# A change to a kernel

A Trainium2 kernel in raw Bass. Each change is traced through the code before it is run; then its result is given, and at the end why.

## The inputs

From the reference program:

~~~python
D_MODEL = 1024
BATCH = 1
SEQ = 256
DEPTH = 2
CTX_LEN = 256
GRID_W = 64
N_HEADS = 8
HEAD_DIM = 64
ATT_W = N_HEADS * HEAD_DIM
WIN_ROWS = 8
WIN_COLS = 16
HY_W = 512
HY_ORDER = 2
HY_SHORT = 3
HY_EMB = 33
HY_BANDS = (HY_EMB - 1) // 2
HY_FILT = 64
HY_DECAY_TARGET = 1e-2
HY_FAST_PCT = 0.3
HY_SLOW_PCT = 1.5
HY_MAX_DECAY = math.log(HY_DECAY_TARGET) / HY_FAST_PCT
HY_MIN_DECAY = math.log(HY_DECAY_TARGET) / HY_SLOW_PCT
HY_DECAY_SHIFT = 0.05
PROJ_W = 3 * ATT_W + 3 * HY_W + 2 * D_MODEL
D_FF = 2816
N_EXPERTS = 8
TOP_K = 2
N_DENSE = (DEPTH + 1) // 2
N_MOE = DEPTH // 2
N_MOD = 6
EPS = 1e-6
kernel_name = "hybrid_na_hyena_moe_dit_block"
_drawn_inputs = setup_inputs
def setup_inputs(seed: int = 0) -> dict:
    key = jax.random.key(seed)
    ks = jax.random.split(key, 32)
    f32 = jnp.float32
    def nrm(k, shape, s):
        return s * jax.random.normal(k, shape, f32)
    D = D_MODEL
    return {
        'x': nrm(ks[0], (BATCH, SEQ, D), 1.0),
        'c': nrm(ks[1], (BATCH, D), 1.0),
        'ctx': nrm(ks[2], (BATCH, CTX_LEN, D), 1.0),
        'c_ctx': nrm(ks[3], (D,), 1.0),
        'w_mod': nrm(ks[4], (DEPTH, D, N_MOD * D), 0.5 * D ** -0.5),
        'b_mod': nrm(ks[5], (DEPTH, N_MOD * D), 0.02),
        'norm1_g': 1.0 + nrm(ks[6], (DEPTH, D), 0.02),
        'norm2_g': 1.0 + nrm(ks[7], (DEPTH, D), 0.02),
        'w_in': nrm(ks[8], (DEPTH, D, PROJ_W), D ** -0.5),
        'rpb': nrm(ks[9], (DEPTH, N_HEADS, 2 * WIN_ROWS - 1, 2 * WIN_COLS - 1), 0.1),
        'hy_conv_w': nrm(ks[10], (DEPTH, HY_SHORT, 3 * HY_W), HY_SHORT ** -0.5),
        'hy_conv_b': nrm(ks[11], (DEPTH, 3 * HY_W), 0.02),
        'hy_w1': nrm(ks[12], (DEPTH, HY_EMB, HY_FILT), HY_EMB ** -0.5),
        'hy_b1': nrm(ks[13], (DEPTH, HY_FILT), 0.1),
        'hy_w2': nrm(ks[14], (DEPTH, HY_FILT, HY_FILT), HY_FILT ** -0.5),
        'hy_b2': nrm(ks[15], (DEPTH, HY_FILT), 0.1),
        'hy_w3': nrm(ks[16], (DEPTH, HY_FILT, HY_ORDER * HY_W), 0.05 * HY_FILT ** -0.5),
        'hy_freq': 1.0 + nrm(ks[17], (DEPTH, 2, HY_FILT), 0.02),
        'hy_bias': nrm(ks[18], (DEPTH, HY_ORDER, HY_W), 0.5),
        'w_pa': nrm(ks[19], (DEPTH, ATT_W, D), ATT_W ** -0.5),
        'w_pb': nrm(ks[20], (DEPTH, HY_W, D), HY_W ** -0.5),
        'w_o': nrm(ks[21], (DEPTH, D, D), D ** -0.5),
        'ffn_w1': nrm(ks[22], (N_DENSE, D, D_FF), D ** -0.5),
        'ffn_w3': nrm(ks[23], (N_DENSE, D, D_FF), D ** -0.5),
        'ffn_w2': nrm(ks[24], (N_DENSE, D_FF, D), D_FF ** -0.5),
        'moe_router': nrm(ks[25], (N_MOE, D, N_EXPERTS), D ** -0.5),
        'moe_w1': nrm(ks[26], (N_MOE, N_EXPERTS, D, D_FF), D ** -0.5),
        'moe_w3': nrm(ks[27], (N_MOE, N_EXPERTS, D, D_FF), D ** -0.5),
        'moe_w2': nrm(ks[28], (N_MOE, N_EXPERTS, D_FF, D), D_FF ** -0.5),
        'final_g': 1.0 + nrm(ks[29], (D,), 0.02),
    }
def setup_inputs(seed=0):
    import zlib
    import numpy as np
    out = dict(_drawn_inputs(seed))
    spreads = {}
    factors = {'norm1_g': 6.966,
     'norm2_g': 15.917,
     'rpb': 48.185,
     'hy_conv_b': 8.0,
     'hy_b1': 3.435,
     'hy_b2': 2.899,
     'hy_freq': 8.0,
     'final_g': 8.87}
    for name, (base, spread) in spreads.items():
        noise = np.random.default_rng([zlib.crc32(name.encode()), seed]).standard_normal(out[name].shape)
        drawn = base * np.exp(spread * noise) if base else spread * noise
        out[name] = __import__('jax').numpy.asarray(drawn.astype(out[name].dtype))
    for name, factor in factors.items():
        out[name] = (out[name] * factor).astype(out[name].dtype)
    return out
~~~

## The kernel

This version passes the check below. Parts that the changes do not touch are left out, as marked.

~~~python
import math
from contextlib import ExitStack
import numpy as np
import concourse.bass as bass
from concourse import mybir
F32 = mybir.dt.float32
R32 = mybir.dt.float32r
U32 = mybir.dt.uint32
ALU = mybir.AluOpType
ACT = mybir.ActivationFunctionType
AX = mybir.AxisListType.X
P = 128
D = 1024
DK = D // P
L = 256
TOK = 2 * L
PROJ = 5120
ATT_W, HY_W = 512, 512
OFF_U, OFF_GA, OFF_GB = 1536, 3072, 4096
HEADS, HD = 8, 64
# ... lines 21 to 31 left out
SCALE = HD ** -0.5
# ... lines 33 to 49 left out
QK_AT = [{0: (0,), 1: (1,), 2: (2,), 3: (3,)}, {0: (0, 1), 1: (2, 3)}]
# ... lines 51 to 59 left out
FF_W = (256, 256, 192)
# ... lines 61 to 87 left out
def build(nc, t, out):
    base, n_units = unit_bases()
    top = ExitStack()
    with top:
        def sem(name):
            return top.enter_context(nc.semaphore(name))
# ... lines 94 to 127 left out
        sq = sb(top, "squares", [P, 2, TOK])
        act1 = sb(top, "filter_act", [P, L + 1])
        lone = sb(top, "lone_taps", [P, 8])
        PS = top.enter_context(nc.psum_tensor("psum", [P, 8, 512], F32))
        st = ExitStack()
        raw = sb(st, "raw_units", [P, 2, 2048])
        WH = sb(st, "units_hi", [P, 2, 2048], R32)
        WL = sb(st, "units_lo", [P, 2, 2048], R32)
# ... lines 136 to 185 left out
        QK = place("qk", 84, [P, 8, TOK])
# ... lines 187 to 189 left out
        S = place("scores", 75, [P, 2, TOK])
# ... lines 191 to 194 left out
        ON = place("att_out", 64, [P, ATT_W])
        OAH = place("att_out_hi", 8, [P, 4, TOK], R32)
        OAL = place("att_out_lo", 16, [P, 4, TOK], R32)
        MH = place("merged_hi", 51, [P, DK, TOK], R32)
        ML = place("merged_lo", 67, [P, DK, TOK], R32)
        part = place("hyena_part", 28, [P, DK, TOK])
# ... lines 201 to 258 left out
        unit_done = sem("unit_done")
        evac = sem("evac")
        dve_chain = sem("dve_chain")
# ... lines 262 to 276 left out
        y_hi, y_lo = sem("y_hi"), sem("y_lo")
        y_sw, y_fold, y_odd, y_lone = sem("y_swapped"), sem("y_fold"), sem("y_odd"), sem("y_lone")
        a_s, a_sc, a_ex, a_t, a_pt, a_o = (sem("a_" + s) for s in ("s", "sc", "ex", "t", "pt", "o"))
# ... lines 280 to 285 stand in the diff
        up_silu, up_mid, up_hi, up_lo = (sem("up_" + s) for s in ("silu", "mid", "hi", "lo"))
        out_done = sem("out_done")
        o_ready = sem("o_ready")
# ... lines 289 to 302 left out
        t_sq, t_sum, t_bias, t_root = (sem("t_" + s) for s in ("sq", "sum", "bias", "root"))
# ... lines 304 to 314 left out
        evb, n = [{}, {}], 0
# ... lines 316 to 354 left out
        def mod_rows_out(l, i):
            return PS[:, 6 if (l, i) == (1, MTRIPS - 1) else MODB, 0:BLK]
        def mod_turn_out(l, i):
# ... lines 358 to 363 stand in the diff
        @block.sync
        def _(sp):
            def load(u, s, dst, src):
# ... lines 367 to 377 left out
            for l in range(2):
# ... lines 379 to 415 left out
                for n in range(WO_U):
                    if n == 2 and l == 0:
                        sp.wait_ge(unit_done, b["wo"])
# ... lines 419 to 434 left out
            sp.wait_ge(unit_done, base[1]["wo"])
# ... lines 436 to 521 left out
        def _(act):
            A = nc.scalar.activation
# ... lines 524 to 575 left out
            att_n = att_q = 0
            for l in range(2):
                b = base[l]
                c0 = 0 if l == 0 else L
                if l == 0:
# ... lines 581 to 591 left out
                    A(svec[:, :, 0:2], cvec, ACT.Silu).then_inc(s_ready, 1)
# ... lines 593 to 617 left out
                for n in range(U_U):
                    u = b["u"] + n + 2
                    hi(u, n % 2, u // 2)
                    act.wait_ge(unit_done, b["u"] + n + 1)
                    for j in range(2):
                        m = 2 * n + j
                        A((UV, *UX)[m // 4][:, m % 4, c0:TOK], PS[:, 2 * (n % 2) + j, c0:TOK], ACT.Identity,
                          bias=cb[:, l, m:m + 1], scale=cw[:, l, 1, m:m + 1]).then_inc(c_ac, 1)
# ... lines 626 to 633 left out
                for o in range(2):
                    for s in range(l, 2):
# ... lines 636 to 643 left out
                        A(swapped[0:HALF, :], PS[HALF:BINS, 4, :], ACT.Copy)
                        A(swapped[HALF:BINS, :], PS[0:HALF, 4, :], ACT.Copy).then_inc(y_sw, 1)
                        act.wait_ge(y_fold, n + 1)
                        if n:
                            act.wait_ge(y_z, n)
                        for ch in range(4):
                            last = A(lone_part[:, ch, :], UV[:, ch, s * L + P:(s + 1) * L], ACT.Identity, scale=lone[:, 4 * o + ch:4 * o + ch + 1])
# ... lines 651 to 656 stand in the diff
                        A(odd[:], PS[:, 7, :].rearrange("p (c j) -> p c j", c=4), ACT.Copy).then_inc(y_odd, 1)
                        if o == 1:
                            act.wait_ge(y_z, n + 1)
                            A(OHH[:, :, s * L:(s + 1) * L], zt[:, :, :], ACT.Copy).then_inc(y_hi, 1)
                        for u in units[1:]:
# ... lines 662 to 664 left out
                act.wait_ge(unit_done, b["qkv"] + QKV_U)
                act.wait_ge(y_lo, l + 2)
                A(V[:, 2:4, :], PS[:, 2:4, :], ACT.Copy).then_inc(evac, 1)
                qkv_hi(5)
                steps = att_steps[l]
                per_pair = len(steps) // 4
                sig_at, half_at = per_pair * 6 // 8, per_pair * 4 // 8
                def probs_out(m):
                    n, width = att_n + m, TOK if steps[m][0] >= 2 else L
                    act.wait_ge(a_t, n + 1)
# ... lines 675 to 693 stand in the diff
                        A(S[:, n % 2, 0:width], S[:, n % 2, 0:width], ACT.Exp, bias=nmax[:, n % 32:n % 32 + 1],
                          accum_out=psums[:, n % 32:n % 32 + 1]).then_inc(a_ex, 1)
                    if 1 <= m <= len(steps):
                        probs_out(m - 1)
                    if r == 0 and 1 <= i <= 4:
                        merge_hi(2 * i + 1)
                    if r == half_at and i < 4:
                        gate_hi(b["merge"] + 2 * i + 2, 7 * l + i + 1, 0)
                    if r == sig_at and i < 4:
                        gate_hi(b["merge"] + 2 * i + 2, 7 * l + i + 1, 1)
                att_n += len(steps)
                for i in range(4):
                    u = b["merge"] + 8 + 2 * i
# ... lines 707 to 709 left out
                    else:
                        merge_hi(16)
                    act.wait_ge(unit_done, u + 1)
# ... lines 713 to 719 stand in the diff
                act.wait_ge(n_lo, items_before[2 * l + 1])
                root_table()
                for n in range(WO_U):
                    if l == 0 or n < 2:
                        hi(b["wo"] + n + 2, n % 2, b["wo"] // 2 + (n + 2) // 2)
                    act.wait_ge(evac, evb[l]["wo"] + n + 1)
# ... lines 726 to 728 left out
                if l == 0:
# ... lines 730 to 732 left out
                    A(srows[:], srows[:], ACT.Silu).then_inc(rows_ready, 1)
                    with act.Fori(0, NB) as i:
                        ahead_loop(b["up"], i, 2, 0)
                        act.wait_ge(unit_done, b["up"] + 2 * i + 1)
                        act.wait_ge(up_lo, i + 1)
                        A(sq[:, :, :], PS[:, 0:2, :], ACT.Silu).then_inc(up_silu, 1)
                        ahead_loop(b["up"], i, 2, 1)
                        act.wait_ge(up_mid, i + 2)
                        A(MDH[:, bass.ds(2 * i, 2), :], sq[:, :, :], ACT.Copy).then_inc(up_hi, 1)
                    act.wait_ge(up_lo, NB + 1)
                    root_table()
                    for m in range(DK):
# ... lines 745 to 747 left out
                        act.wait_ge(evac, evb[0]["down"] + m + 1)
                        norm_square(2, m)
                else:
                    act.wait_ge(unit_done, n_units)
                    norm_hi(3, SHIFT2, mo_h)
            def tokens_hi(hf):
                for c in range(2):
                    act.wait_ge(h_tr, 2 * hf + c + 1)
                    A(HTH[:, c, hf * 512:(hf + 1) * 512], PS[:, HTB[2 * hf + c], :], ACT.Copy).then_inc(h_ev, 1)
# ... lines 757 to 759 left out
            A(gt[:, :, 1:2], gt[:, :, 0:1], ACT.Exp).then_inc(r_ev, 1)
            def experts(g):
                def gathered(i):
                    for j in range(0, GATHER_STEPS[i], 2):
                        act.wait_ge(g_pe, gather_steps_before(g, i) + j + 1)
                        A(*gather_out(i, j), ACT.Copy).then_inc(g_act, 1)
                def silu(e, r):
# ... lines 767 to 770 left out
                    A(sil[:, :, 0:FF_W[r]], up_out(0, FF_W[r]), ACT.Silu).then_inc(e_silu, 1)
# ... lines 772 to 774 left out
                def high(e):
                    s = scatters_before(g, e)
                    for i, (a, b) in enumerate(PIECES):
# ... lines 778 to 780 left out
                        A(YH[0:CAP, a:b], YO[0:CAP, a:b], ACT.Copy).then_inc(y_high, 1)
                def tokens_turned():
                    for c in range(2):
                        act.wait_ge(x_pe, 2 * c + 1)
                        A(XT[:, c, 0:4 * P], PS[:, 6, :], ACT.Copy).then_inc(x_act, 1)
                    act.wait_ge(x_pe, 5)
                    A(gate_rows[:, 0:4 * P], PS[:, 6, :], ACT.Copy).then_inc(x_act, 1)
                def select_turned():
                    for q in range(4 if g else 1):
                        act.wait_ge(p_tr, 4 * g - 3 + q + 1 if g else 1)
                        if g:
                            A(selTs[0:CAP, 2 * q:2 * q + 2, :], PS[0:CAP, 6 + q % 2, :].rearrange("p (e t) -> p e t", e=2), ACT.Copy).then_inc(p_selT, 1)
# ... lines 793 to 835 left out
        def _(dve):
            V_ = nc.vector
            TT, TS, STT = V_.tensor_tensor, V_.tensor_scalar, V_.scalar_tensor_tensor
# ... lines 839 to 935 left out
            att_n = att_q = 0
            for l in range(2):
# ... lines 938 to 979 left out
                def folded(n):
# ... lines 981 to 983 left out
                    TT(fold[:, 1], up, down[:, :, ::-1], ALU.subtract).then_inc(y_fold, 1)
                for n in range(U_U):
                    if n == 2:
                        dve.wait_ge(evac, evb[l]["u"] + 2)
# ... lines 988 to 999 left out
                    last.then_inc(evac, 1)
# ... lines 1001 to 1009 left out
                dve.wait_ge(evac, evb[l]["qkv"])
                def qk_out(n):
                    dve.wait_ge(unit_done, b["qkv"] + n + 1)
                    first = c0 if n < 2 else 0
                    V_.tensor_copy(QK[:, 2 * n:2 * n + 2, first:TOK],
                                   PS[:, 2 * (n % 2):2 * (n % 2) + 2, first:TOK]).then_inc(evac, 1)
                for o in range(2):
                    for s in range(l, 2):
                        n = conv_items
                        units = QK_AT[l][n - 4 * l]
# ... lines 1020 to 1033 left out
                        TT(Y[:, 2, :], Y[:, 2, :], pt[:, 0, :], ALU.add).then_inc(y_y, 1)
# ... lines 1035 to 1042 left out
                        cols = slice(s * L, (s + 1) * L)
# ... lines 1044 to 1048 left out
                        link(TT(zt[:, :, 0:P], zt[:, :, 0:P], lone_part[:], ALU.add))
                        dst = zt[:, :, :] if o else UV[:, :, cols]
                        TT(dst, zt[:, :, :], UX[o][:, :, cols], ALU.mult).then_inc(y_z, 1)
                        if l and o == 0:
                            dve.wait_ge(y_z, n + 1)
                            folded(n + 1)
                        if o:
                            dve.wait_ge(y_hi, conv_c + 1)
# ... lines 1057 to 1063 stand in the diff
                def v_out(half):
                    dve.wait_ge(unit_done, b["qkv"] + QKV_U)
                    dve.wait_ge(y_lo, conv_c)
                    V_.tensor_copy(V[:, 2 * half:2 * half + 2, :], PS[:, 2 * half:2 * half + 2, :]).then_inc(evac, 1)
                def bias_masked(h):
                    TT(bias[:, h:h + 4, :], bias[:, h:h + 4, :], mask[:].unsqueeze(1).to_broadcast([P, 4, 6 * GRID]),
                       ALU.add).then_inc(a_bias, 1)
# ... lines 1071 to 1079 left out
                steps = att_steps[l]
                per_pair = len(steps) // 4
                half_at, low_at = per_pair * 4 // 8, per_pair - 1
                for m in range(len(steps) + 4):
                    if m < len(steps):
                        n, (qc, h) = att_n + m, steps[m]
                        width = TOK if qc >= 2 else L
# ... lines 1087 to 1096 stand in the diff
                    if m >= 2 and m - 2 < len(steps) and steps[m - 2][1] == HEADS - 1:
                        n = att_n + m - 2
                        dve.wait_ge(a_ex, n + 1)
                        r0 = (n + 1 - HEADS) % 32
                        link(V_.reciprocal(rsum[:, r0:r0 + HEADS], psums[:, r0:r0 + HEADS]))
                        V_.tensor_copy(rs[:].rearrange("p (h d) -> p h d", h=HEADS),
                                       rsum[:, r0:r0 + HEADS].unsqueeze(2).to_broadcast([P, HEADS, HD])).then_inc(a_rb, 1)
                    if m >= 3 and m - 3 < len(steps) and steps[m - 3][1] == HEADS - 1:
# ... lines 1105 to 1122 stand in the diff
                    if r == low_at and i < 4:
                        gate_lo(b["merge"] + 2 * i + 2, 7 * l + i + 1, 1)
                att_n += len(steps)
                for i in range(4):
                    u = b["merge"] + 8 + 2 * i
                    sg, bank = sgs[i % 2], 4 * (i % 2)
# ... lines 1129 to 1133 left out
                    dve.wait_ge(m_sig, 4 * l + i + 1)
                    dve.wait_ge(unit_done, u + 2)
                    link(STT(sg[:, :, c0:TOK], sg[:, :, c0:TOK], 1.0, PS[:, bank + 2:bank + 4, c0:TOK], ALU.add, ALU.mult))
                    TT(sg[:, :, c0:TOK], sg[:, :, c0:TOK], part[:, 2 * i:2 * i + 2, c0:TOK], ALU.add).then_inc(m_sum, 1)
                    merge_lo(8 + 2 * i + 3)
                    dve.wait_ge(m_hi, 4 * l + i + 1)
                    STT(ML[:, 2 * i:2 * i + 2, c0:TOK], sg[:, :, c0:TOK], 0.5, MH[:, 2 * i:2 * i + 2, c0:TOK].bitcast(F32),
                        ALU.mult, ALU.subtract).then_inc(m_lo, 1)
                for n in range(WO_U):
                    dve.wait_ge(unit_done, b["wo"] + n + 1)
                    for j in range(2):
                        for s in range(l, 2):
                            m = 2 * n + j
                            cols = slice(s * L, (s + 1) * L)
                            last = STT(X[:, m, cols], PS[:, 2 * (n % 2) + j, cols], mod[:, MCH * l + GATE1 * DK + m, s:s + 1],
                                       X[:, m, cols], ALU.mult, ALU.add)
                    last.then_inc(evac, 1)
# ... lines 1151 to 1153 left out
                if l == 0:
# ... lines 1155 to 1158 left out
                    with dve.Fori(0, NB) as i:
# ... lines 1160 to 1162 left out
                        dve.wait_ge(unit_done, b["up"] + 2 * i + 2)
                        TT(sq[:, :, :], sq[:, :, :], PS[:, 2:4, :], ALU.mult).then_inc(up_mid, 1)
                        dve.wait_ge(up_hi, i + 1)
                        TT(MDL[:, bass.ds(2 * i, 2), :], sq[:, :, :], MDH[:, bass.ds(2 * i, 2), :].bitcast(F32),
                           ALU.subtract).then_inc(up_lo, 1)
# ... lines 1168 to 1170 left out
                    for m in range(DK):
# ... lines 1172 to 1176 left out
                        dve.wait_ge(unit_done, b["down"] + 2 * m + 2)
                        for s in range(2):
                            cols = slice(s * L, (s + 1) * L)
                            last = STT(X[:, m, cols], PS[:, m % 2, cols], mod[:, GATE2 * DK + m, s:s + 1],
                                       X[:, m, cols], ALU.mult, ALU.add)
                        last.then_inc(evac, 1)
# ... lines 1183 to 1388 left out
        def _(pe):
            MM, TR = nc.tensor.matmul, nc.tensor.transpose
            def mm3(o, wh, wl, xh, xl, first, last):
                MM(o, wh, xh, start=first, stop=False)
                MM(o, wh, xl, start=False, stop=False)
                return MM(o, wl, xh, start=False, stop=last)
            def ready(u):
                pe.wait_ge(lo_done, u + 1)
            def cols(s, k, j):
                a = k * BLK + j * P
                return slice(a, a + P)
            def features(s, banks, c0, xh, xl, ks=range(DK), wk=None):
                for j in range(2):
                    for n, k in enumerate(ks):
                        w = n if wk is None else wk + n
                        last = mm3(PS[:, banks + j, c0:TOK], WH[:, s, cols(s, w, j)], WL[:, s, cols(s, w, j)],
                                   xh[:, k, c0:TOK], xl[:, k, c0:TOK], n == 0, n == len(ks) - 1)
                return last
# ... lines 1407 to 1472 left out
            def filter_spectra(l, first=0, end=8):
                for q in range(first, end):
                    bank = spectrum_bank(l, q)
# ... lines 1476 to 1524 left out
            att_n = att_q = 0
            for l in range(2):
# ... lines 1527 to 1535 left out
                def qk_half(n, j):
                    first = c0 if n < 2 else 0
                    if j == 0:
                        ready(b["qkv"] + n)
                        pe.wait_ge(evac, evb[l]["qkv"] + n - 1)
                    for k in range(DK):
                        last = mm3(PS[:, 2 * (n % 2) + j, first:TOK], WH[:, n % 2, cols(n % 2, k, j)], WL[:, n % 2, cols(n % 2, k, j)],
                                   HH[:, k, first:TOK], HL[:, k, first:TOK], k == 0, k == DK - 1)
                    if j == 1:
                        last.then_inc(unit_done, 1)
                pe.wait_ge(evac, evb[l]["u"] + 2)
                pe.wait_ge(n_lo, items_before[2 * l + 1])
                for o in range(2):
                    for s in range(l, 2):
                        n = conv_items
                        units = QK_AT[l][n - 4 * l]
# ... lines 1552 to 1562 left out
                        MM(PS[:, 6, :], dftf[:, 0:BINS], VT[:, 0, :], start=True, stop=True)
                        MM(PS[:, 7, :], dftf[:, BINS:2 * BINS], VT[:, 1, :], start=True, stop=True).then_inc(y_d, 1)
                        for c in range(2):
                            rows = slice(c * HALF, (c + 1) * HALF)
# ... lines 1567 to 1572 stand in the diff
                            for g in range(2):
                                MM(PS[:, 6 + g, of], Y[:, g, of], dfti[:, g, :], start=ch == 0, stop=False, skip_group_check=True)
                        for ch in range(4):
                            of = slice(ch * P, (ch + 1) * P)
                            for g in range(2):
                                rows = slice(g * HALF, (g + 1) * HALF)
# ... lines 1579 to 1585 stand in the diff
                    ready(b["qkv"] + n)
                    for tc in range(4):
                        if n == 4 and tc % 2 == 0:
                            pe.wait_ge(evac, evb[l]["qkv"] + 3 + tc // 2)
                        for q in range(4):
                            k = 4 * (n - 4) + q
                            w = slice(q * ATT_W, (q + 1) * ATT_W)
                            x_ = slice(tc * P, (tc + 1) * P)
                            MM(PS[:, tc, :], HH[:, k, x_], WH[:, n % 2, w], start=k == 0, stop=False)
                            MM(PS[:, tc, :], HL[:, k, x_], WH[:, n % 2, w], start=False, stop=False)
                            last = MM(PS[:, tc, :], HH[:, k, x_], WL[:, n % 2, w], start=False, stop=k == DK - 1)
                    last.then_inc(unit_done, 1)
                pe.wait_ge(y_z, conv_items)
# ... lines 1599 to 1611 stand in the diff
                    pe.wait_ge(a_ex, n + 1)
                    if n:
                        pe.wait_ge(a_pt, n)
                    pe.wait_ge(a_on, att_q)
                    for kc in range(4 if steps[m][0] >= 2 else 2):
                        last = TR(PS[:, 6, kc * P:(kc + 1) * P], S[:, n % 2, kc * P:(kc + 1) * P], ident)
                    last.then_inc(a_t, 1)
                def attend(m):
                    n, (qc, h) = att_n + m, steps[m]
                    pe.wait_ge(a_pt, n + 2)
                    if h == 0:
                        pe.wait_ge(a_on, att_q)
# ... lines 1624 to 1629 left out
                def sums_turn(turned):
                    pe.wait_ge(a_rb, att_q + 1)
                    pe.wait_ge(a_pt, att_n + turned)
# ... lines 1633 to 1635 left out
                def gate_b(t_):
# ... lines 1637 to 1640 left out
                    if r == 0:
                        pe.wait_ge(g_sig, 4 * l + i)
                        if i == 0:
                            pe.wait_ge(evac, evb[l]["merge"])
                    if r == (8 if i else 0):
                        ready(u)
                    if r == 16:
                        ready(u + 1)
                        pe.wait_ge(g_part, 4 * l + i)
# ... lines 1650 to 1660 stand in the diff
                    if r in (15, 23):
                        last.then_inc(unit_done, 1)
                def gate_a0(r):
                    if r == 0:
                        pe.wait_ge(half_lo, 7 * l + 4)
                        pe.wait_ge(g_sig, 4 * l + 4)
# ... lines 1667 to 1673 stand in the diff
                    if r == 15:
                        last.then_inc(unit_done, 1)
                def beside(m, third):
                    if m < len(steps):
                        for t_ in range(m * per_step + third * per_step // 3, m * per_step + (third + 1) * per_step // 3):
                            gate_b(t_)
                    else:
                        q = 3 * (m - len(steps)) + third
# ... lines 1682 to 1689 stand in the diff
                    if 1 <= m <= len(steps):
                        turn(m - 1)
                    beside(m, 1)
                    beside(m, 2)
                    if m >= 3 and steps[m - 3][1] == HEADS - 1:
# ... lines 1695 to 1701 stand in the diff
                        pe.wait_ge(half_lo, 7 * l + 4 + i)
                        if i >= 2:
                            pe.wait_ge(m_sig, 4 * l + i - 1)
                        for j in range(2):
                            if j:
                                ready(u)
                            for k in range(DK):
                                last = mm3(PS[:, bank + j, c0:TOK], WH[:, 0, cols(0, k, j)], WL[:, 0, cols(0, k, j)],
# ... lines 1710 to 1712 left out
                        last.then_inc(unit_done, 1)
                    ready(u + 1)
                    if i == 0:
# ... lines 1716 to 1722 stand in the diff
                    if n == 0:
                        for k in range(DK):
                            if k % 2 == 0:
                                pe.wait_ge(m_lo, 4 * l + 1 + k // 2)
                            for j in range(2):
                                last = mm3(PS[:, j, c0:TOK], WH[:, 0, cols(0, k, j)], WL[:, 0, cols(0, k, j)],
# ... lines 1729 to 1731 left out
                    last.then_inc(unit_done, 1)
# ... lines 1733 to 1735 left out
                if l == 0:
                    mod_units(0, LATE_TRIP)
                    ready(b["up"])
                    pe.wait_ge(evac, evb[0]["wo"] + WO_U)
                    streamed(1, 0).then_inc(unit_done, 1)
                    def up_second(i):
                        ready(b["up"] + 2 * i + 1)
                        pe.wait_ge(up_mid, i + 1)
                        features(1, 2, 0, HH, HL).then_inc(unit_done, 1)
                    up_second(0)
                    mod_turn(0, LATE_TRIP)
                    with pe.Fori(1, NB) as i:
                        ready(b["up"] + 2 * i)
                        pe.wait_ge(up_silu, i + 1)
                        features(0, 0, 0, HH, HL).then_inc(unit_done, 1)
                        up_second(i)
                    pe.wait_ge(up_silu, NB + 1)
                    for m in range(DK):
                        pe.wait_ge(evac, evb[l]["down"] + m - 1)
                        for s in range(2):
# ... lines 1756 to 1763 left out
                            last.then_inc(unit_done, 1)
# ... lines 1765 to 1784 left out
            MM(PS[:, 5, NE:2 * NE], ones[:], msk[:, 0, :], start=False, stop=True, skip_group_check=True).then_inc(r_rank, 1)
            MM(PS[:, 4, 0:NE], ones[:], msk[:, 0, :], start=True, stop=False)
            MM(PS[:, 4, 0:NE], ones[:], msk[:, 1, :], start=False, stop=True).then_inc(r_cnt, 1)
            pe.wait_ge(h_ev, 2)
            pe.wait_ge(h_lo, 2)
            def experts(g):
# ... lines 1791 to 1814 left out
                def up(e, kind, r):
                    n, m = unit_at(g, e, kind, r), ROUNDS * (NE * g + e) + r
                    w, bank = FF_W[r], (0, 2)[kind == "up3"]
# ... lines 1818 to 1957 left out
        self.eng, self.sem, self.n, self.i, self.per = eng, sem, 0, None, 0
# ... lines 1959 to 2002 left out
def kernel(**inputs):
# ... lines 2004 to 2014 left out
    def units(w, rows, cols):
# ... lines 2016 to 2065 left out
~~~

## The check

Each version is built for the chip and then run in the instruction-level simulator with its race detector on. The run must end, and the outputs must be finite and agree with the reference within bounds. A version can fail by a data race, a semaphore race, a deadlock, NaN or inf, wrong values, a read of memory that it has not written, or a refusal by the build. The simulator fills memory that was never written with NaN and refuses most reads of bytes that still belong to an earlier tile.

## Change 1, to the kernel above

~~~diff
--- before.py
+++ after.py
@@ -280,6 +280,7 @@
         a_on, a_ot, a_hi, a_lo = (sem("a_" + s) for s in ("on", "ot", "hi", "lo"))
         a_bias = sem("a_bias")
         a_rb = sem("a_rb")
+        a_on0, a_hi0, a_lo0 = (sem("a_" + s) for s in ("on_half", "hi_half", "lo_half"))
         g_sig, g_part = sem("gate_b_sig"), sem("gate_b_part")
         half_done, half_hi, half_lo = (sem("half_" + s) for s in ("done", "hi", "lo"))
         m_sig, m_sum, m_hi, m_lo = (sem("m_" + s) for s in ("sig", "sum", "hi", "lo"))
@@ -358,6 +359,12 @@
             return PS[:, 6, BLK:2 * BLK] if (l, i) == (1, MTRIPS - 1) else PS[:, MTB, 0:BLK]
         def up_out(bank, w):
             return PS[:, bank:bank + 2, :].rearrange("p b (r f) -> p (b r) f", f=BLK)[:, 0:ROUNDS, 0:w]
+        def att_gates(l):
+            return PS[:, 0, :].rearrange("p (j t) -> p j t", j=2) if l else PS[:, 0:2, :]
+        def att_proj(l):
+            return PS[:, 1, :].rearrange("p (j t) -> p j t", j=2) if l else PS[:, 2:4, :]
+        def score_bank(l, n):
+            return (4, 5, 2, 3)[n % 4] if l else 4 + n % 2
         def part_out(bank, r, w):
             return PS[:, bank + r // 2, r % 2 * BLK:r % 2 * BLK + w]
         block = top.enter_context(nc.Block())
@@ -651,6 +658,10 @@
                         last.then_inc(y_lone, 1)
                         units = QK_AT[l][n - 4 * l]
                         qkv_hi(units[0])
+                        if n == 3:
+                            act.wait_ge(unit_done, b["qkv"] + 4)
+                            act.wait_ge(evac, evb[0]["qkv"] + 3)
+                            A(QK[:, 6:8, :], PS[:, 2:4, :], ACT.Copy).then_inc(evac, 1)
                         act.wait_ge(y_i, n + 1)
                         if n:
                             act.wait_ge(y_z, n)
@@ -675,19 +686,26 @@
                     if n >= 4:
                         act.wait_ge(a_o, n // 2 - 1)
                     A(PTS[n // 2 % 2][:, n % 2, 0:width], PS[:, 6, 0:width], ACT.Copy).then_inc(a_pt, 1)
-                def heads_out(qc):
-                    act.wait_ge(a_on, att_q + 1)
-                    A(OAH[:, :, qc * P:(qc + 1) * P], ON[:].rearrange("p (c q) -> p c q", c=4),
-                      ACT.Copy).then_inc(a_hi, 1)
+                def heads_out(qc, last):
+                    def part(c):
+                        return A(OAH[:, c, qc * P:(qc + 1) * P], ON[:].rearrange("p (c q) -> p c q", c=4)[:, c], ACT.Copy)
+                    if last:
+                        act.wait_ge(a_on0, l + 1)
+                        part(slice(0, 2)).then_inc(a_hi0, 1)
+                        act.wait_ge(a_on, att_q + 1)
+                        part(slice(2, 4)).then_inc(a_hi, 1)
+                    else:
+                        act.wait_ge(a_on, att_q + 1)
+                        part(slice(0, 4)).then_inc(a_hi, 1)
                 for m in range(len(steps) + 4):
                     if m >= 4 and steps[m - 4][1] == HEADS - 1:
-                        heads_out(steps[m - 4][0])
+                        heads_out(steps[m - 4][0], m == len(steps) + 3)
                         att_q += 1
                     i, r = divmod(m, per_pair)
                     if r == sig_at and i < 4:
                         act.wait_ge(unit_done, b["merge"] + 2 * i + 1)
                         act.wait_ge(g_part, 4 * l + i)
-                        A(sq[:, :, c0:TOK], PS[:, 0:2, c0:TOK], ACT.Tanh, scale=0.5).then_inc(g_sig, 1)
+                        A(sq[:, :, c0:TOK], att_gates(l), ACT.Tanh, scale=0.5).then_inc(g_sig, 1)
                     if m < len(steps):
                         n, width = att_n + m, TOK if steps[m][0] >= 2 else L
                         act.wait_ge(a_sc, n + 1)
@@ -713,7 +731,7 @@
                     if i >= 2:
                         act.wait_ge(m_lo, 4 * l + i - 1)
                     sg, bank = sgs[i % 2], 4 * (i % 2)
-                    A(sg[:, :, c0:TOK], PS[:, bank:bank + 2, c0:TOK], ACT.Tanh, scale=0.5).then_inc(m_sig, 1)
+                    A(sg[:, :, c0:TOK], PS[:, bank:bank + 2, c0:TOK] if i else att_gates(l), ACT.Tanh, scale=0.5).then_inc(m_sig, 1)
                     merge_hi(8 + 2 * i + 3)
                     act.wait_ge(m_sum, 4 * l + i + 1)
                     A(MH[:, 2 * i:2 * i + 2, c0:TOK], sg[:, :, c0:TOK], ACT.Identity, scale=0.5).then_inc(m_hi, 1)
@@ -1057,7 +1075,8 @@
                             TT(OHL[:, :, cols], zt[:, :, :], OHH[:, :, cols].bitcast(F32), ALU.subtract).then_inc(y_lo, 1)
                             conv_c += 1
                         for u in units:
-                            qk_out(u)
+                            if (l, u) != (0, 3):
+                                qk_out(u)
                         for u in units[l:]:
                             lo(b["qkv"] + u + 2, u % 2)
                         conv_items += 1
@@ -1087,10 +1106,10 @@
                         dve.wait_ge(a_s, n + 1)
                         if n >= 2:
                             dve.wait_ge(a_t, n - 1)
-                        last = TS(S[:, n % 2, 0:L], PS[:, 4 + n % 2, 0:L], SCALE, None, ALU.mult)
+                        last = TS(S[:, n % 2, 0:L], PS[:, score_bank(l, n), 0:L], SCALE, None, ALU.mult)
                         if qc >= 2:
                             bs = bias[:, h, (3 - qc) * P:(3 - qc) * P + L]
-                            last = STT(S[:, n % 2, L:TOK], PS[:, 4 + n % 2, L:TOK], SCALE, bs, ALU.mult, ALU.add)
+                            last = STT(S[:, n % 2, L:TOK], PS[:, score_bank(l, n), L:TOK], SCALE, bs, ALU.mult, ALU.add)
                         link(last)
                         V_.tensor_reduce(nmax[:, n % 32:n % 32 + 1], S[:, n % 2, 0:width], AX, ALU.max,
                                          negate=True).then_inc(a_sc, 1)
@@ -1105,18 +1124,30 @@
                         dve.wait_ge(a_o, (att_n + m - 2) // 2)
                         link(V_.tensor_copy(ON[:], PS[:, 7, :]))
                         dve.wait_ge(a_ot, att_q + 1)
-                        TT(ON[:], ON[:], PS[:, 6, :], ALU.mult).then_inc(a_on, 1)
+                        if m == len(steps) + 2:
+                            TT(ON[:, 0:2 * P], ON[:, 0:2 * P], PS[:, 6, 0:2 * P], ALU.mult).then_inc(a_on0, 1)
+                            TT(ON[:, 2 * P:4 * P], ON[:, 2 * P:4 * P], PS[:, 6, 2 * P:4 * P], ALU.mult).then_inc(a_on, 1)
+                        else:
+                            TT(ON[:], ON[:], PS[:, 6, :], ALU.mult).then_inc(a_on, 1)
                     if m >= 4 and steps[m - 4][1] == HEADS - 1:
                         qc = steps[m - 4][0]
-                        dve.wait_ge(a_hi, att_q + 1)
-                        TT(OAL[:, :, qc * P:(qc + 1) * P], ON[:].rearrange("p (c q) -> p c q", c=4),
-                           OAH[:, :, qc * P:(qc + 1) * P].bitcast(F32), ALU.subtract).then_inc(a_lo, 1)
+                        def rest(c):
+                            return TT(OAL[:, c, qc * P:(qc + 1) * P], ON[:].rearrange("p (c q) -> p c q", c=4)[:, c],
+                                      OAH[:, c, qc * P:(qc + 1) * P].bitcast(F32), ALU.subtract)
+                        if m == len(steps) + 3:
+                            dve.wait_ge(a_hi0, l + 1)
+                            rest(slice(0, 2)).then_inc(a_lo0, 1)
+                            dve.wait_ge(a_hi, att_q + 1)
+                            rest(slice(2, 4)).then_inc(a_lo, 1)
+                        else:
+                            dve.wait_ge(a_hi, att_q + 1)
+                            rest(slice(0, 4)).then_inc(a_lo, 1)
                         att_q += 1
                     i, r = divmod(m, per_pair)
                     if r == 0 and 1 <= i <= 4:
                         dve.wait_ge(g_sig, 4 * l + i)
                         dve.wait_ge(unit_done, b["merge"] + 2 * i)
-                        STT(part[:, 2 * i - 2:2 * i, c0:TOK], sq[:, :, c0:TOK], 1.0, PS[:, 2:4, c0:TOK], ALU.add, ALU.mult).then_inc(g_part, 1)
+                        STT(part[:, 2 * i - 2:2 * i, c0:TOK], sq[:, :, c0:TOK], 1.0, att_proj(l), ALU.add, ALU.mult).then_inc(g_part, 1)
                         merge_lo(2 * i + 1)
                     if r == half_at and i < 4:
                         gate_lo(b["merge"] + 2 * i + 2, 7 * l + i + 1, 0)
@@ -1567,6 +1598,8 @@
                             last = MM(PS[rows, 4, :], dftf[:, 2 * BINS + c * HALF:2 * BINS + (c + 1) * HALF], VT[:, c, :], start=True, stop=True)
                         last.then_inc(y_d, 1)
                         qk_half(units[0], 1)
+                        if n == 4:
+                            qk_half(units[1], 0)
                         pe.wait_ge(y_y, n + 1)
                         for ch in range(4):
                             of = slice(ch * P, (ch + 1) * P)
@@ -1579,7 +1612,7 @@
                                 last = MM(PS[:, 6 + g, of], Y[rows, 2, of], dfti[rows, 2, :], start=False, stop=True, skip_group_check=True)
                         last.then_inc(y_i, 1)
                         for u in units[1:]:
-                            for j in range(2):
+                            for j in range(n == 4, 2):
                                 qk_half(u, j)
                         conv_items += 1
                 for n in range(4, QKV_U):
@@ -1599,13 +1632,15 @@
                 steps = att_steps[l]
                 per_step = 96 // len(steps)
                 def scores(m):
-                    if att_n + m:
+                    if l:
+                        pe.wait_ge(a_sc, att_n + max(0, m - 2))
+                    elif m:
                         pe.wait_ge(a_sc, att_n + m)
                     for n in (att_n + m, att_n + m + 1):
                         qc, h = steps[n - att_n]
                         r = slice(HD * (h % 2), HD * (h % 2) + HD)
                         width = TOK if qc >= 2 else L
-                        MM(PS[:, 4 + n % 2, 0:width], QK[r, h // 2, qc * P:(qc + 1) * P], QK[r, 4 + h // 2, 0:width],
+                        MM(PS[:, score_bank(l, n), 0:width], QK[r, h // 2, qc * P:(qc + 1) * P], QK[r, 4 + h // 2, 0:width],
                            start=True, stop=True).then_inc(a_s, 1)
                 def turn(m):
                     n = att_n + m
@@ -1650,11 +1685,11 @@
                         pe.wait_ge(y_lo, conv_items // 2)
                     if r < 16:
                         j, k = divmod(r, DK)
-                        last = mm3(PS[:, j, c0:TOK], WH[:, 0, cols(0, k, j)], WL[:, 0, cols(0, k, j)],
+                        last = mm3(att_gates(l)[:, j], WH[:, 0, cols(0, k, j)], WL[:, 0, cols(0, k, j)],
                                    HH[:, k, c0:TOK], HL[:, k, c0:TOK], k == 0, k == DK - 1)
                     else:
                         j, k = divmod(r - 16, 4)
-                        last = mm3(PS[:, 2 + j, c0:TOK], WH[:, 1, cols(1, k, j)], WL[:, 1, cols(1, k, j)],
+                        last = mm3(att_proj(l)[:, j], WH[:, 1, cols(1, k, j)], WL[:, 1, cols(1, k, j)],
                                    OHH[:, k, c0:TOK], OHL[:, k, c0:TOK], k == 0, k == 3)
                     if r == 7:
                         last.then_inc(half_done, 1)
@@ -1667,7 +1702,7 @@
                     if r == 8:
                         ready(b["merge"] + 8)
                     j, k = divmod(r, DK)
-                    last = mm3(PS[:, j, c0:TOK], WH[:, 0, cols(0, k, j)], WL[:, 0, cols(0, k, j)],
+                    last = mm3(att_gates(l)[:, j], WH[:, 0, cols(0, k, j)], WL[:, 0, cols(0, k, j)],
                                HH[:, k, c0:TOK], HL[:, k, c0:TOK], k == 0, k == DK - 1)
                     if r == 7:
                         last.then_inc(half_done, 1)
@@ -1682,8 +1717,12 @@
                         for r in range(q * 16 // 9, (q + 1) * 16 // 9):
                             gate_a0(r)
                 for m in range(len(steps) + 3):
-                    if m < len(steps) and m % 2 == 0:
-                        scores(m)
+                    if l and m == 0:
+                        scores(0)
+                        pe.wait_ge(evac, evb[l]["merge"])
+                    ahead = m + 2 * l
+                    if ahead < len(steps) and m % 2 == 0:
+                        scores(ahead)
                     if m >= 4 and m % 2 == 0:
                         attend(m - 4)
                     beside(m, 0)
@@ -1695,7 +1734,7 @@
                         sums_turn(min(m, len(steps)))
                         att_q += 1
                 att_n += len(steps)
-                pe.wait_ge(a_lo, att_q)
+                pe.wait_ge(a_lo0, l + 1)
                 for i in range(4):
                     u, bank = b["merge"] + 8 + 2 * i, 4 * (i % 2)
                     if i:
@@ -1716,7 +1755,16 @@
                         pe.wait_ge(g_part, 4 * l + 4)
                     if i >= 2:
                         pe.wait_ge(m_sum, 4 * l + i - 1)
-                    features(1, bank + 2, c0, OAH, OAL, range(4)).then_inc(unit_done, 1)
+                    if i == 0:
+                        for j in range(2):
+                            for k in range(4):
+                                if j == 0 and k == 2:
+                                    pe.wait_ge(a_lo, att_q)
+                                last = mm3(PS[:, bank + 2 + j, c0:TOK], WH[:, 1, cols(1, k, j)], WL[:, 1, cols(1, k, j)],
+                                           OAH[:, k, c0:TOK], OAL[:, k, c0:TOK], k == 0, k == 3)
+                        last.then_inc(unit_done, 1)
+                    else:
+                        features(1, bank + 2, c0, OAH, OAL, range(4)).then_inc(unit_done, 1)
                 for n in range(WO_U):
                     ready(b["wo"] + n)
                     pe.wait_ge(evac, evb[l]["wo"] + n - 1)
~~~

### Trace

1. Hunks in order.
 - Three semaphores are added: `a_on0`, `a_hi0`, `a_lo0`.
 - `att_gates`, `att_proj` and `score_bank` are added. For l=1 gates sit in bank 0, projections in bank 1 and scores rotate over 4,5,2,3. For l=0 the banks stay as they were.
 - ACT at n==3 copies banks 2,3 to `QK[:, 6:8, :]` and increments `evac`.
 - ACT `heads_out` is split for the last query chunk, and both Tanh reads move to `att_gates`, the second for i=0 only.
 - DVE skips `qk_out(3)` at l=0, reads scores by `score_bank`, halves the last ON product and remainder, and reads `att_proj`.
 - PE moves `qk_half(1, 0)` ahead of the `y_y` wait at n=4. Scores run two steps ahead at l=1. Gate outputs change banks. The `a_lo` wait becomes `a_lo0`, with `a_lo` at k=2.

2. Semaphores and helpers. Each new semaphore is incremented once per layer, by one engine, and waited at l+1. The total number allocated cannot be formed, but three is a small growth against the 256 on the core, of which some are reserved. `PS[:, 0, :]` rearranged gives [P,2,256], which matches `sq[:, :, 256:512]`. At l=0 it is [P,2,512] with c0=0. Indexing `[:, j]` gives 256 or 512 columns, equal to `HH[:, k, c0:TOK]`. Shapes close.

3. ACT evacuation of unit 3. `QK_AT[0][3]` is (3,). PE issues `qk_half(3, 1)`, which increments `unit_done` to qkv+4, before `pe.wait_ge(y_y, n + 1)`. ACT's wait therefore needs nothing that ACT itself does later in the item. `evac` at +3 comes from DVE's `qk_out(0..2)`, the last at the end of item 2. No cycle.
 Can two engines meet one `evac` threshold? ACT increments only after +3 is seen, making +4. DVE's next increment is in `v_out`, behind `unit_done` at qkv+QKV_U. PE reaches that only after its tc=2 wait for `evb+3+1`, which is +4. The value order is fixed: three by DVE, then ACT. Banks 2,3 are overwritten at tc=2 only behind that wait. Totals are unchanged.

4. The wait lost with `qk_out(3)`. DVE next runs `lo(b["qkv"]+5, 1)`, which rewrites WL slot 1, read by unit 3. Is DVE still behind unit 3? The body of `lo` is left out. However, item 3's `y_i` matmuls follow `qk_half(3, 1)` on PE, and the item's `y_z` result consumes the inverse transform. The Trainium skill's TensorE page says that MATMULs start and complete in program order, so a DVE instruction behind `y_i` (or `y_odd`) is also behind unit 3's reads. DVE's exact wait in 1035 to 1048 is left out, but the product needs that data.
 `QK[:, 6:8]` is now written before item 3's `y_z`. `place("qk", 84, ...)` puts it at 96 to 100, if the offsets are KiB. None of the printed placements covers that range; some are left out, so only this much can be said. Its readers are the score matmuls, behind +4. ACT may read PSUM and write SBUF, so the operand is legal.

5. `qk_half(1, 0)` early, l=1, n=4. It needs `lo_done` for qkv+1 and `evac >= evb[1]["qkv"]+0`. The printed `hi(b["u"]+n+2, ...)` runs two units ahead, so with `U_U` units its last trip prepares qkv+1. The qkv phase itself starts its `lo` calls at u+2, so qkv+1 is not waiting on this item. The `evac` threshold is the one DVE already waited for before the items. Bank 2 is not among the printed conv banks 4,6,7. Afterwards `range(True, 2)` yields only j=1, so `unit_done` is still raised once. At n=5 `range(False, 2)` gives both halves. Closed.

6. Gates and projections at l=1. Two accumulation groups now share bank 0: j=0 in columns 0:256, then j=1 in 256:512. Does j=1's start harm j=0? The PSUM page of the Trainium skill says that a start clears bits over the whole bank but leaves the data. r runs 0..7 for j=0, ending with stop, before r=8 starts j=1, so no further accumulation into j=0 follows. Bank 1 behaves likewise with r=16..19 and 20..23.
 Reuse: at r=0 of pair i PE waits `g_sig >= 4+i`, after ACT's Tanh of bank 0. At r=16 it waits `g_part >= 4+i`, after DVE's read of bank 1. ACT reads bank 0 only after `unit_done` of r=15. `gate_a0` waits `g_sig >= 8`. ACT then reads it for i=0 with the same helper. At i=2 PE returns to banks 0,1 behind `m_sig >= 5`, with `g_part >= 8` already met at i=0.

7. Scores ahead, l=1, att_n=32, 16 steps. `scores(0)`: waits a_sc≥32; n=32,33 in banks 4,5. Then `evac` merge, then `scores(2)`: banks 2,3, a_sc≥32. That merge wait is the one gate_b used before writing banks 0 and, later, 2, so V is out of them. At m=2, `scores(4)` waits a_sc≥34: n=36,37 reuse 4,5 after n=32,33 were read. At m=4, `scores(6)` waits ≥36 for banks 2,3 of n=34,35. At m=12, `scores(14)` waits ≥44, with n=46,47 reusing banks 2,3 of n=42,43. At m=14 ahead=16 stops. Each step is issued once.
 Deadlock? a_sc≥32+m needs DVE step n=31+m, which waits a_t≥30+m, the turn of step m-3, issued at PE m-2. DVE's ON work at m=10 waits `attend(6)` at PE m=10; PE there needs a_sc≥42, and DVE has finished step 9 already. `sums_turn(10)` needs a_pt≥42, and ACT's step 9 follows `turn(9)` in the same trip. No cycle.
 Different row tiles: even and odd heads use partitions 0:64 and 64:128. Consecutive n go to different banks, and a reused bank has been read first. The TensorE row-tile hazard does not arise.

8. Do merge writes to banks 2,3 at i=0 meet the last scores, n=46,47? `turn(15)` waits a_ex≥48, and each Exp follows its a_sc, hence DVE's reads. Closed, and `g_part >= 8` adds a second order.

9. Split ON, last chunk. DVE at m=len+2 links the ON copy, waits `a_ot`, then multiplies columns 0:256 (`a_on0`) and 256:512 (`a_on`). ON's "(c q)" view makes columns 0:256 exactly c=0,1. ACT at m=len+3 has the last flag true, reads c 0:2 after `a_on0` and 2:4 after `a_on`. DVE's remainders wait `a_hi0` and `a_hi`, each downstream of the matching product, so the same-engine read-after-write has a semaphore path. Non-last chunks keep the full slice.

10. PE's relaxed wait. At i=0, k=0,1 read all the token columns c0:TOK of OAH/OAL. Earlier chunks' `a_lo` increments precede `a_lo0` on the DVE queue, and DVE was behind ACT's `a_hi` for each. At j=0,k=2 comes `a_lo >= att_q` (4, then 6), both counts still one per chunk. Then j=1 runs behind the same wait. Did the old early `a_lo` also protect banks 6,7, read by DVE's ON copy and product? i=0 writes only 2,3; i=1 writes 6,7 after `a_lo` has been taken. The weight slices `cols(1, k, j)` equal those `features` used.

11. Weighing. The riskiest access is the use of banks 2,3 for scores, closed by the `evac` merge wait, the lagged `a_sc` waits and `turn(15)`'s a_ex wait. The second `evac` writer is closed by ACT's +3 wait and PE's +4 wait. What remains is the unseen layout around `QK[:, 6:8]` and the hidden `lo` waits; no printed line turns either into a fault. The forecast is a pass.

Verdict before the run: it passes the check (chance of passing: 83 in 100).

### Result

The version passed the check.

## Why change 1 passed

A near version failed with a data race:

~~~text
PsumBankConflict: PSUM bank conflict (core 0): DVE READ(psum) and the earlier Activation READ(psum) both use PSUM bank 4, partitions 0-31, and nothing orders them: the earlier instruction is Activation instruction #143 and engine DVE is only synchronized with Activation instructions through #140.
Prior Instruction I-2470 : ACT Activation wait:S[a_t]>=15 out=[dt.float32@scores_set:[[1024, 128], [1, 256]]] in=[dt.float32@psum_set+2048:[[4096, 128], [1, 256]], 0, 0.125, 0] func=ActivationFunctionType.Copy  update:S[a_context_scores]++1
[cut]
~~~

From that version to this one (the hunks that bear on the fault; 12 others are left out):

~~~diff
--- before.py
+++ after.py
@@ -281,5 +281,4 @@
         a_bias = sem("a_bias")
         a_rb = sem("a_rb")
-        a_ctx = sem("a_context_scores")
         a_on0, a_hi0, a_lo0 = (sem("a_" + s) for s in ("on_half", "hi_half", "lo_half"))
         g_sig, g_part = sem("gate_b_sig"), sem("gate_b_part")
@@ -697,12 +706,7 @@
                         act.wait_ge(unit_done, b["merge"] + 2 * i + 1)
                         act.wait_ge(g_part, 4 * l + i)
-                        A(sq[:, :, c0:TOK], PS[:, 0:2, c0:TOK], ACT.Tanh, scale=0.5).then_inc(g_sig, 1)
+                        A(sq[:, :, c0:TOK], att_gates(l), ACT.Tanh, scale=0.5).then_inc(g_sig, 1)
                     if m < len(steps):
                         n, width = att_n + m, TOK if steps[m][0] >= 2 else L
-                        if width == TOK:
-                            act.wait_ge(a_s, n + 1)
-                            if n >= 2:
-                                act.wait_ge(a_t, n - 1)
-                            A(S[:, n % 2, 0:L], PS[:, 4 + n % 2, 0:L], ACT.Copy, scale=SCALE).then_inc(a_ctx, 1)
                         act.wait_ge(a_sc, n + 1)
                         A(S[:, n % 2, 0:width], S[:, n % 2, 0:width], ACT.Exp, bias=nmax[:, n % 32:n % 32 + 1],
@@ -1102,12 +1107,9 @@
                         if n >= 2:
                             dve.wait_ge(a_t, n - 1)
-                        if qc < 2:
-                            last = TS(S[:, n % 2, 0:L], PS[:, 4 + n % 2, 0:L], SCALE, None, ALU.mult)
-                        else:
+                        last = TS(S[:, n % 2, 0:L], PS[:, score_bank(l, n), 0:L], SCALE, None, ALU.mult)
+                        if qc >= 2:
                             bs = bias[:, h, (3 - qc) * P:(3 - qc) * P + L]
-                            last = STT(S[:, n % 2, L:TOK], PS[:, 4 + n % 2, L:TOK], SCALE, bs, ALU.mult, ALU.add)
+                            last = STT(S[:, n % 2, L:TOK], PS[:, score_bank(l, n), L:TOK], SCALE, bs, ALU.mult, ALU.add)
                         link(last)
-                        if qc >= 2:
-                            dve.wait_ge(a_ctx, 16 * l + m - (len(steps) - 16) + 1)
                         V_.tensor_reduce(nmax[:, n % 32:n % 32 + 1], S[:, n % 2, 0:width], AX, ALU.max,
                                          negate=True).then_inc(a_sc, 1)
~~~

Score reads could most easily have broken. Each late step's bank, selected by `score_bank(l, n)`, feeds two reads: `TS(S[:, n % 2, 0:L], PS[:, score_bank(l, n), 0:L], ...)` and the `STT` over `L:TOK`. Both stay on DVE, so two engines never read one score bank together.

The near version gave columns 0:256 to ACT, `A(S[:, n % 2, 0:L], PS[:, 4 + n % 2, 0:L], ACT.Copy, scale=SCALE).then_inc(a_ctx, 1)`, and left `STT` on DVE. I-2470 matches: offset 2048 is bank 4, 256 columns, `a_t>=15` is n=16, and it increments `a_context_scores`. The DVE instruction is cut; it is likely the `STT` of that step. DVE waited on `a_ctx` only after `link(last)`, so nothing ordered the two reads. Disjoint columns do not help. The message states the rule per bank and partitions, and the Trainium skill's PSUM page agrees: reads against reads collide per bank and quadrant.

The new use of banks 2 and 3 holds through `pe.wait_ge(evac, evb[l]["merge"])` and the lagged `a_sc` wait. ACT's `QK[:, 6:8, :]` copy is kept apart by `evac` at +3 before it and +4 after it. The simulator pass is not a chip run.

The trace in hindsight. The forecast was right. Steps 3, 7 and 8 decided it: the counts 34, 36, 44 and 48 recompute, as do banks 4, 5, 2, 3 and the `a_lo` values 4 and 6. The trace did not ask whether ACT and DVE might read one score bank together, the near version's fault; the code answers it, since both reads are on DVE. Steps 4 and 5 rested on left-out lines (`lo`, the placements, unit numbering). Step 10's order of `a_lo` before `a_lo0` was claimed from DVE queue order without a page. The pass settles the open doubts over the `QK[:, 6:8]` layout and the hidden `lo` waits for the simulator only.

To carry over. When one step's reads of a PSUM bank are split between ACT and DVE, check for a semaphore between the two reads themselves; disjoint columns, or a wait placed after both, do not keep them apart.
